# A change to a kernel

A Trainium2 kernel in raw Bass. Each change is traced through the code before it is run; then its result is given, and at the end why.

## The inputs

From the reference program:

~~~python
D_MODEL = 2048
BATCH = 1
SEQ = 256
DEPTH = 1
D_MIX = D_MODEL
SSD_WIDTH = D_MIX // 2
ATT_WIDTH = D_MIX - SSD_WIDTH
SSD_HEAD_DIM = 64
SSD_HEADS = SSD_WIDTH // SSD_HEAD_DIM
SSD_GROUPS = 2
SSD_STATE = 128
SSD_CHUNK = 128
CONV_WIDTH = 4
CONV_CH = SSD_WIDTH + 2 * SSD_GROUPS * SSD_STATE
ATT_HEAD_DIM = 64
ATT_HEADS = ATT_WIDTH // ATT_HEAD_DIM
ATT_KV_HEADS = 4
ATT_GROUP = ATT_HEADS // ATT_KV_HEADS
KV_WIDTH = ATT_KV_HEADS * ATT_HEAD_DIM
CMP_BLOCK = 32
CMP_STRIDE = 16
CMP_HIDDEN = 256
SEL_BLOCK = 64
N_SELECT = 16
WINDOW = 512
Q_BLOCK = 128
N_BRANCH = 3
ROPE_THETA = 500000.0
ROPE_DIM = ATT_HEAD_DIM // 4
D_FF = -((-8 * D_MODEL) // (3 * 256)) * 256
NORM_EPS = 1e-6
NEG_INF = -1e30
FORCE_SCORE = 1e4
IN_WIDTHS = (SSD_WIDTH, CONV_CH, SSD_HEADS, ATT_WIDTH, KV_WIDTH, KV_WIDTH, KV_WIDTH, KV_WIDTH, KV_WIDTH, KV_WIDTH, ATT_HEADS * N_BRANCH)
D_IN = sum(IN_WIDTHS)
D_MIX_2 = D_MODEL
D_FOX = D_MIX_2 // 2
D_HGRN = D_MIX_2 - D_FOX
FOX_HEADS = 8
def setup_inputs(seed=0):
    out = dict(first_inputs(seed))
    for name, value in second_inputs(seed + 1).items():
        if name != "x":
            out[name + "_2"] = value
    return out
def setup_inputs(seed=0):
    import zlib
    import numpy as np
    out = dict(_drawn_inputs(seed))
    spreads = {}
    factors = {'conv_b': 2.723,
     'cmp_pe_k': 8.0,
     'g_mix_pre_2': 2.698,
     'g_hgrn_out_2': 34.892,
     'g_mix_post_2': 32.732,
     'g_ffn_pre_2': 41.439,
     'conv_b_2': 40.329,
     'g_ffn_post_2': 187.303,
     'g_ple_in_2': 189.705,
     'g_ple_post_2': 200.0}
    for name, (base, spread) in spreads.items():
        noise = np.random.default_rng([zlib.crc32(name.encode()), seed]).standard_normal(out[name].shape)
        drawn = base * np.exp(spread * noise) if base else spread * noise
        out[name] = jnp.asarray(drawn.astype(out[name].dtype))
    for name, factor in factors.items():
        out[name] = (out[name] * factor).astype(out[name].dtype)
    return out
~~~

## The kernel

This version passes the check below. Parts that the changes do not touch are left out, as marked.

~~~python
from contextlib import ExitStack
import numpy as np
import concourse.bass as bass
from concourse import mybir
F32 = mybir.dt.float32
F32R = mybir.dt.float32r
U8 = mybir.dt.uint8
ALU = mybir.AluOpType
ACT = mybir.ActivationFunctionType
AX = mybir.AxisListType
ds = bass.ds
P = 128
TOK = 256
NT = TOK // P
D = 2048
KT = D // P
EPS = 1e-6
NEG = -1e30
SSD_W = 1024
SSD_H = 16
SSD_G = 2
CONV1 = 1536
CK1 = CONV1 // P
HD = 64
NH = 16
NKV = 4
CMP_BLOCK, CMP_STRIDE, CMP_HID = 32, 16, 256
NCMP = (TOK - CMP_BLOCK) // CMP_STRIDE + 1
ROPE_HALF = HD // 4 // 2
O_Z, O_XBC = 0, SSD_W
# ... lines 31 to 46 left out
CW = 512
SK = 2
RING = 4
# ... lines 50 to 56 left out
V_ATTN, V_FFN, V_GMIX, V_GFFN, V_GPLE, V_SSD, V_CB = 0, 16, 32, 48, 64, 80, 88
V_FIN, V_CW, V_PEK, V_PEV, V_CW2, V_CB2 = 100, 116, 164, 180, 196, 460
V_N = 548
B_DT, B_ALOG, B_DSK, B_BF, B_GO, B_N = 0, 16, 32, 48, 56, 184
# ... lines 61 to 72 left out
        end = np.arange(NCMP) * CMP_STRIDE + CMP_BLOCK - 1
# ... lines 74 to 102 left out
    out, chunk, step = {}, 0, 0
# ... lines 104 to 110 left out
def two_blocks(nc, a, upto=99):
    G, WIDTH = plan()
    NSTEP = len(WIDTH)
    ctx = ExitStack()
    with ctx:
        def at(name, shape, dt, offset):
            size = int(np.prod(shape[1:])) * (1 if dt == U8 else 4)
            assert offset % 32 == 0 and offset + size <= nc.sbuf_usable_end, (name, offset + size)
            return nc.alloc_sbuf_tensor_at(name, shape, dt, offset=offset)
# ... lines 120 to 125 left out
        H = at("H", [P, NT, D], F32, o_h)
        o_a = o_h + NT * D * 4
        AH = at("AH", [P, KT, TOK], F32R, o_a)
        AL = at("AL", [P, KT, TOK], F32R, o_a + KT * TOK * 4)
        FO = at("FO", [P, NT, D], F32, o_a)
        PH = at("PH", [P, 2, TOK], F32R, o_a + NT * D * 4)
        PL = at("PL", [P, 2, TOK], F32R, o_a + NT * D * 4 + 2048)
        JQ = at("JQ", [P, NT, CW], F32, o_a + NT * D * 4 + 4096)
        o_c = o_a + 2 * KT * TOK * 4
        C = at("C", [P, C_N], F32, o_c)
# ... lines 136 to 138 left out
        VT = at("VT", [P, V_N], F32, o_c)
        o_c += (V_N * 4 + 31) // 32 * 32
        BV = at("BV", [P, B_N], F32, o_c)
# ... lines 142 to 155 left out
        XN = at("XN", [P, NT, D], F32, o_b)
# ... lines 157 to 160 left out
        Z1 = at("Z1", [P, NT, D_IN1], F32, o_b)
        o_w = o_b + NT * D_IN1 * 4
        VR = at("VR", [P, 6, P], F32, o_w + 2 * 16384)
        W1K = at("W1K", [P, KT, CMP_HID], F32, o_w)
        W1V = at("W1V", [P, KT, CMP_HID], F32, o_w + 16384)
        XC = at("XC", [P, CK1, TOK], F32, o_w + 2 * 16384)
        XT = at("XT", [P, NT, SSD_W], F32, o_gp)
        BT = at("BT", [P, SSD_G, P], F32, o_w + 2 * 16384 + 12288)
        YOFF = at("YOFF", [P, SSD_W], F32, o_w + 21504)
        KSD = at("KSD", [P, 2, NT, NKV, 2, HD], F32, o_w + 8192)
        JUNK = at("JUNK", [P, NT, SSD_W], F32, o_w)
        YS = at("YS", [P, NT, SSD_W], F32, o_w + 2 * 16384)
# ... lines 173 to 176 left out
        KFV = at("KFV", [P, KT, 60], F32, o_w + 2 * 16384 + 3840)
        o_m = o_w + 2 * 16384 + 2 * 8192
        HK = at("HK", [P, 2, 60], F32, o_m)
        HV = at("HV", [P, 2, NKV, 4, 32], F32, o_w)
        HT_ = at("HT_", [P, 2 * CMP_HID], F32, o_w + 4096)
        RK = at("RK", [P, 4, NKV, ROPE_HALF], F32, o_w + 16384)
        KCT = at("KCT", [P, 60], F32, o_m + 512)
        W2K = at("W2K", [P, 2, 2, HD], F32, o_m + 768)
        W2V = at("W2V", [P, 2, HD], F32, o_m + 1792)
        BD = at("BD", [P, NKV, 4, HD], F32, o_w + 25600)
        SD = at("SD", [P, 16, 16], F32, o_m + 2304)
        AT = at("AT", [P, 256], F32, o_w + 30720)
        M = at("M", [P, NT, SSD_H, P], F32, o_a)
        XD = at("XD", [P, NT, SSD_W], F32, o_a + 16384)
        XS = at("XS", [P, SSD_W], F32, o_a + 24576)
        STA = at("STA", [P, SSD_G, CW], F32, o_a + 28672)
        QT = at("QT", [P, 8, TOK], F32, o_a)
        KTT = at("KTT", [P, 2, NKV, TOK], F32, o_a + 8192)
        S = at("S", [P, 2, 2, 2, TOK], F32, o_a + 16384)
        PT = at("PT", [P, 2, 2, 4, P], F32, o_a + 24576)
        SC = at("SC", [P, NT, NH, NCMP], F32, o_a + 16384)
# ... lines 198 to 229 left out
        pg = ctx.enter_context(nc.psum_tensor("pg", [P, 4, CW], F32))
        pt = ctx.enter_context(nc.psum_tensor("pt", [P, 4, CW], F32))
        def sem(name):
            return ctx.enter_context(nc.semaphore(name))
        raw_landed = [sem(f"raw_landed{i}") for i in range(RING)]
        hi_ready, lo_ready, step_used = sem("hi_ready"), sem("lo_ready"), sem("step_used")
# ... lines 236 to 241 stand in the diff
        consts_set, vec_turned, vec_ready = sem("consts_set"), sem("vec_turned"), sem("vec_ready")
        ss1, root, rstd_ready = sem("ss1"), sem("root"), sem("rstd_ready")
        sq_ready, gained = sem("sq_ready"), sem("gained")
        xn0, xn1 = sem("xn0"), sem("xn1")
        turned, a_hi, a_lo = sem("turned"), sem("a_hi"), sem("a_lo")
# ... lines 247 to 252 stand in the diff
        xt_turned, xt_a, xt_d = sem("xt_turned"), sem("xt_a"), sem("xt_d")
        dt_exp, dt_u, dt_ln, alog_exp, adt_ready = sem("dt_exp"), sem("dt_u"), sem("dt_ln"), sem("alog_exp"), sem("adt_ready")
        acum_sum, acum_ready, decay_col = sem("acum_sum"), sem("acum_ready"), sem("decay_col")
        row_sum, seg_ready, seg_exp = sem("row_sum"), sem("seg_ready"), sem("seg_exp")
        cb_sum, m_ready, xs_ready = sem("cb_sum"), sem("m_ready"), sem("xs_ready")
        yd_sum, st_sum, st_ready, yo_sum, z_silu, ys_ready = (
            sem("yd_sum"), sem("st_sum"), sem("st_ready"), sem("yo_sum"), sem("z_silu"), sem("ys_ready"))
        q_turned, q_out, cs_sum, cs_ready, cs_exp = sem("q_turned"), sem("q_out"), sem("cs_sum"), sem("cs_ready"), sem("cs_exp")
# ... lines 261 to 283 left out
        def bc(ap, *shape):
            return ap.to_broadcast([P, *shape])
        def chunks_read(eng, n):
            for t in range(NT):
                eng.wait_ge(chunk_out[t], n)
# ... lines 289 to 299 left out
        def _(sp):
            def load(dst, src, s):
# ... lines 302 to 321 stand in the diff
                    n = s + j
                    if n >= RING:
                        sp.wait_ge(lo_ready, n - RING + 1 + d)
# ... lines 325 to 330 stand in the diff
                    (wa, ca, _), (wb, cb, _) = ch[0], ch[1]
                    with sp.Fori(0, NFF) as i:
                        chunk(wa, i * CW + ca, CW, 0, S_, N, i * (2 * S_))
# ... lines 334 to 340 stand in the diff
                        chunk(*ch[c], 0, S_, N + c * S_, 0)
                elif S_ == FKT // SK:
# ... lines 343 to 358 left out
        def _(pool):
            def load(dst, src, s):
                pool.dma_start(dst, src).then_inc(s, 16)
# ... lines 362 to 383 left out
            if upto >= 2:
                chunks_read(pool, G["in1"]["C"] + 9)
                pool.wait_ge(xt_turned, 2)
# ... lines 387 to 394 stand in the diff
                    for t in range(NT):
                        x = Z1[:, t, o:o + NKV * HD].rearrange("p (h d) -> p h d", d=HD)
# ... lines 397 to 402 left out
                        pool.tensor_tensor(RK[:, 3], x1, sn, ALU.mult).then_inc(k_rot, 1)
                        n += 1
                        pool.wait_ge(k_rot, n)
                        pool.tensor_tensor(x1, RK[:, 0], RK[:, 1], ALU.subtract)
# ... lines 407 to 414 stand in the diff
                pool.wait_ge(hg_silu, 1)
# ... lines 416 to 429 left out
        def _(act):
# ... lines 431 to 434 left out
            def link(ins):
                chain[0] += 1
                ins.then_inc(act_chain, 1)
                act.wait_ge(act_chain, chain[0])
            def split(n, d=0, w=None):
                if n >= NSTEP:
                    return
                w = SK * (w or WIDTH[n])
                act.wait_ge(raw_landed[n % RING], 16 * (n // RING + 1) + d * (16 // RING))
                if n >= RING:
                    act.wait_ge(step_used, n - RING + 1 + d)
                A(whi[:, n % RING, 0:w], raw[:, n % RING, 0:w], ACT.Copy).then_inc(hi_ready, 1)
# ... lines 447 to 486 left out
            def norm(i, src, n, junk, dst):
                link(A(junk, src, ACT.Square, accum_out=SM[:, 0:1]))
                act.wait_ge(ss1, i + 1)
                A(SM[:, 2:4], SM[:, 0:2], ACT.Sqrt, scale=1.0 / n, bias=EPSC[:, 0:1]).then_inc(root, 1)
                if dst is not None:
                    act.wait_ge(rstd_ready, i + 1)
                    A(dst, src, ACT.Copy, scale=SM[:, 4:5]).then_inc(xn0, 1)
            def post_root(i):
                act.wait_ge(ss1, i + 1)
                A(SM[:, 2:4], SM[:, 0:2], ACT.Sqrt, scale=1.0 / D, bias=EPSC[:, 0:1]).then_inc(root, 1)
            def prep(p, cols, hi, c):
                for g in (2 * c, 2 * c + 1):
                    act.wait_ge(turned, p * 8 + g + 1)
                    src = pt[:, g % 4, :].rearrange("p (k n) -> p k n", k=2)
                    for k in range(2):
                        kt = 2 * g + k
                        w = cols(kt)
                        sc = 1.0 if w is None else VT[:, w:w + 1]
                        ins = A(hi[:, kt, :], src[:, k, :], ACT.Copy, scale=sc)
                    ins.then_inc(a_hi, 1)
            def behind(p, cols, hi):
                return {(c + 1, 1): lambda c=c: prep(p, cols, hi, c) for c in range(3)}
            def silu(g):
                act.wait_ge(cv_sum, g + 1)
# ... lines 511 to 516 stand in the diff
                            bias=VT[:, V_CB + kt:V_CB + kt + 1], scale=VT[:, V_CW + 3 * CK1 + kt:V_CW + 3 * CK1 + kt + 1])
                ins.then_inc(cv_first, 1)
            def z_gate():
                chunks_read(act, G["in1"]["C"] + 2)
                A(Z1[:, :, O_Z:O_Z + SSD_W], Z1[:, :, O_Z:O_Z + SSD_W], ACT.Silu).then_inc(z_silu, 1)
            def x_back():
# ... lines 523 to 526 left out
                ins.then_inc(xt_a, 1)
            def dt_exps():
                act.wait_ge(dt_u, 1)
                A(SD[:, 2:4, :], SD[:, 2:4, :], ACT.Exp, scale=-1.0).then_inc(dt_exp, 1)
                A(SD[:, 14, :], BV[:, B_ALOG:B_ALOG + 16], ACT.Exp).then_inc(alog_exp, 1)
            def dt_log():
                act.wait_ge(dt_u, 2)
                A(SD[:, 6:8, :], SD[:, 4:6, :], ACT.Ln).then_inc(dt_ln, 1)
            def decays():
# ... lines 536 to 545 stand in the diff
                act.wait_ge(hv_zero, 1)
                for m in range(2):
                    for h in range(NKV):
# ... lines 549 to 572 stand in the diff
                A(KTT[:, 0, :, :], pt[:, 0:2, :].rearrange("p b (c n) -> p (b c) n", n=TOK), ACT.Copy).then_inc(k_out, 1)
                for u in range(17):
# ... lines 575 to 582 left out
                    if u >= 1:
# ... lines 584 to 586 left out
                        A(PT[:, (u - 1) % 2, 0], bank4(0), ACT.Copy).then_inc(p_out0, 1)
# ... lines 588 to 590 left out
            def ffn(g, hooks, between):
                N, S_ = g["N"], g["S"]
# ... lines 593 to 692 left out
            def hgrn():
# ... lines 694 to 696 left out
                for l in range(8):
                    act.wait_ge(lv_diff, l + 1)
                    if l == 0:
# ... lines 700 to 703 left out
                        A(x[:, :, 3, :], x[:, :, 3, :], ACT.Exp).then_inc(lv_exp, 1)
                    elif l == 1:
# ... lines 706 to 708 left out
                        A(x[:, :, 1, :], y[:, :, 1, :], ACT.Exp).then_inc(lv_exp, 1)
                    else:
                        A(LG[l % 2][:], LG[l % 2][:], ACT.Exp).then_inc(lv_exp, 1)
                act.wait_ge(ho_sum, 1)
                sq = LG1[:].rearrange("p (t n) -> p t n", t=2)
                for t in range(NT):
# ... lines 715 to 729 stand in the diff
                (6, 4): dt_exps, (6, 6): dt_log, (7, 4): decays,
# ... lines 731 to 820 left out
        def _(dve):
# ... lines 822 to 825 left out
            def link(ins):
                chain[0] += 1
                ins.then_inc(dve_chain, 1)
                dve.wait_ge(dve_chain, chain[0])
            def split(n, d=0, w=None):
                if n >= NSTEP:
                    return
                w = SK * (w or WIDTH[n])
                dve.wait_ge(hi_ready, n + 1 + d)
                V.tensor_tensor(wlo[:, n % RING, 0:w], raw[:, n % RING, 0:w], whi[:, n % RING, 0:w].bitcast(F32),
                                ALU.subtract).then_inc(lo_ready, 1)
# ... lines 837 to 900 left out
            def norm(i, src, n, junk, dst, before=False):
                V.tensor_tensor_reduce(junk, src, src, 1.0, 0.0, ALU.mult, ALU.add, SM[:, 1:2]).then_inc(ss1, 1)
                rstd(i, n, before)
                if dst is not None:
                    V.tensor_scalar(dst, src, SM[:, 5:6], None, ALU.mult).then_inc(xn1, 1)
# ... lines 906 to 913 left out
            def prep(p, cols, hi, lo, c):
                for g in (2 * c, 2 * c + 1):
                    dve.wait_ge(a_hi, p * 8 + g + 1)
                    src = pt[:, g % 4, :].rearrange("p (k n) -> p k n", k=2)
                    for k in range(2):
                        kt = 2 * g + k
                        w = cols(kt)
                        sc = 1.0 if w is None else VT[:, w:w + 1]
                        ins = V.scalar_tensor_tensor(lo[:, kt, :], src[:, k, :], sc, hi[:, kt, :].bitcast(F32),
                                                     ALU.mult, ALU.subtract)
                    ins.then_inc(a_lo, 1)
# ... lines 925 to 962 left out
            def dt_rest():
# ... lines 964 to 973 left out
                V.tensor_tensor(dt2(2), dt2(4), bc(SD[:, 14, :].unsqueeze(1), 2, 16), ALU.mult).then_inc(adt_ready, 1)
            def x_back():
# ... lines 976 to 979 left out
                ins.then_inc(xt_d, 1)
            def a_sums():
                dve.wait_ge(acum_sum, 1)
                link(V.tensor_copy(dt2(8), pt[:, 3, 0:32].rearrange("p (t h) -> p t h", t=2)))
                link(V.tensor_copy(SD[:, 12, :], SD[:, 9, :]))
                V.tensor_tensor(SD[:, 11, :], pt[:, 3, 32:48], SD[:, 8, :], ALU.subtract).then_inc(acum_ready, 1)
# ... lines 986 to 1000 stand in the diff
                                              bc(C[:, C_NEGT:C_NEGT + P].unsqueeze(1), 4, P), ALU.add)
# ... lines 1002 to 1040 stand in the diff
            RT = XT[:, 0, 0:512].rearrange("p (a h d) -> p a h d", a=4, h=16)
            CM = XT[:, 0, 512:512 + NT * NCMP]
            CX = XT[:, 0, 600:664]
            OT = XT[:, 0, 704:960].rearrange("p (h d) -> p h d", d=HD)
# ... lines 1045 to 1051 stand in the diff
                        x1, x2 = x[:, :, 0:ROPE_HALF], x[:, :, ROPE_HALF:2 * ROPE_HALF]
                        cs = bc(C[:, C_COS + t * ROPE_HALF:C_COS + (t + 1) * ROPE_HALF].unsqueeze(1), h, ROPE_HALF)
# ... lines 1054 to 1062 left out
                dve.wait_ge(cs_sum, 1)
                sc = SC[:].rearrange("p t (h e) i -> p t e h i", e=2)
# ... lines 1065 to 1071 stand in the diff
                for t in range(NT):
                    ins = V.tensor_tensor(SC[:, t], SC[:, t], bc(CM[:, t * NCMP:(t + 1) * NCMP].unsqueeze(1), 16, NCMP), ALU.add)
# ... lines 1074 to 1076 left out
                V.tensor_tensor(flat, flat, bc(CX[:, 0:32].unsqueeze(2), 32, NCMP), ALU.subtract).then_inc(cs_ready, 1)
# ... lines 1078 to 1086 left out
                ins.then_inc(pc_ready, 1)
                dve.wait_ge(pc_turned, 1)
# ... lines 1089 to 1094 stand in the diff
                V.tensor_copy(KTT[:, 1, :, :], pt[:, 2:4, :].rearrange("p b (c n) -> p (b c) n", n=TOK)).then_inc(k_out, 1)
                dve.wait_ge(oc_out, 2)
                for u in range(18):
                    if u < 16:
                        b, t, kv = units[u]
# ... lines 1100 to 1104 left out
                        for e in range(2):
                            V.tensor_tensor(S[:, u % 2, e, :, 0:nk], pg[:, 2 * (u % 2) + e, 0:2 * nk].rearrange("p (a n) -> p a n", a=2),
                                            bc(mask.unsqueeze(1), 2, nk), ALU.add).then_inc(s_masked, 1)
                        dve.wait_ge(s_masked, 2 * u + 2)
                        link(V.tensor_reduce(NM[:, 4 * u:4 * u + 4], S[:, u % 2, :, :, 0:nk].rearrange("p e a n -> p (e a) n"), AX.X, ALU.max))
                        V.tensor_scalar(NM[:, 4 * u:4 * u + 4], NM[:, 4 * u:4 * u + 4], -HD ** -0.5, None, ALU.mult).then_inc(s_max, 1)
# ... lines 1111 to 1115 left out
                    if u >= 2:
                        v = u - 2
                        b, t, kv = units[v]
# ... lines 1119 to 1128 left out
            def ffn(g, hooks, between):
                N = g["N"]
# ... lines 1131 to 1246 left out
            def hgrn():
# ... lines 1248 to 1315 left out
                V.tensor_reduce(HN[:, 0:16], sq, AX.X, ALU.add).then_inc(hn_sq, 1)
                dve.wait_ge(hn_root, 1)
                link(V.tensor_scalar(HN[:, 32:48], HN[:, 0:16], 1.0 / P, EPS, ALU.mult, ALU.add))
                refine(HN[:, 0:16], HN[:, 32:48], HN[:, 16:32], HN[:, 48:64])
# ... lines 1320 to 1338 stand in the diff
                (10, 2): lambda: kv_flat(0), (10, 3): lambda: kv_flat(1), (10, 4): lambda: kv_flat(2), (10, 5): lambda: kv_flat(3),
            }, loop=False)
            if upto < 3: return
# ... lines 1342 to 1349 stand in the diff
            f1_in = lambda c: lambda: prep(2, lambda k: V_FFN + k, AH, AL, c)
# ... lines 1351 to 1456 left out
        def _(pe):
# ... lines 1458 to 1472 left out
            def chunk(g, c, j0=0, j1=None, dc=0, dn=0, hi=AH, lo=AL, before=None):
                C_ = g["C"] + c
                w = g["chunks"][c][2]
                for j in range(j0, g["S"] if j1 is None else j1):
                    if j == 0 and (C_ >= 2 or not isinstance(dc, int)):
                        chunks_read(pe, C_ - 1 + dc)
                    if before:
                        before(j)
                    step(g["N"] + c * g["S"] + j, dn, 2 * (C_ % 2), SK * j, w, j == 0, j == g["S"] - 1, hi, lo)
# ... lines 1482 to 1491 left out
            def first(p, src, quarter, hi, lo, g, when={0: (0, 1), 1: (2,), 3: (3,)}):
                def before(j):
                    for c in when.get(j, ()):
                        quarter(c)
                        turn(p, src, c)
                    pe.wait_ge(a_lo, p * 8 + j + 1)
                chunk(g, 0, hi=hi, lo=lo, before=before)
# ... lines 1499 to 1511 left out
            def stream(g, hooks={}, loop=True):
                n = len(g["chunks"])
                chunk(g, 1)
                loops = uniform_pairs(g)
                if loops > 2 and loop:
                    with pe.Fori(0, loops - 1) as i:
                        for c in (2, 3):
                            chunk(g, c, dc=i * 2, dn=i * (2 * g["S"]))
                    done = 2 * loops
                else:
                    done = 2
                for c in range(done, n):
                    chunk(g, c, before=lambda j: hooks.get((c, j), no)())
            def conv_turn(c):
                chunks_read(pe, G["in1"]["C"] + c + 1)
                for g in (2 * (c - 2), 2 * (c - 2) + 1):
                    if g >= 4:
                        pe.wait_ge(cv_sum, g - 3)
                    for k in range(2):
                        for t in range(NT):
                            c0 = O_XBC + (2 * g + k) * P
                            ins = tr(pt[:, g % 4, (2 * k + t) * P:(2 * k + t + 1) * P], Z1[:, t, c0:c0 + P], ident)
                    ins.then_inc(cv_turned, 1)
# ... lines 1535 to 1553 left out
            def kv_turn():
                pe.wait_ge(kv_twice, 1)
                pe.wait_ge(xt_d, 1)
# ... lines 1557 to 1563 left out
            def ssd():
                def hidden(i):
                    w, x = ((W1K, KFK), (W1V, KFV))[i]
                    for k in range(KT):
                        ins = mm(pt[0:60, 0, i * CMP_HID:(i + 1) * CMP_HID], x[:, k, :], w[:, k, :], start=k == 0, stop=k == KT - 1)
                    return ins
                def rows(t):
# ... lines 1571 to 1593 stand in the diff
                for h in range(NKV):
                    for m in range(2):
# ... lines 1596 to 1632 stand in the diff
                for t in range(NT):
# ... lines 1634 to 1651 left out
                for i in range(2):
                    for kv in range(NKV):
                        for t in range(NT):
                            src = KSD[:, i, t, kv].rearrange("p a d -> p (a d)")
                            c0 = (kv % 2) * TOK + t * P
# ... lines 1657 to 1818 left out
            def hgrn():
# ... lines 1820 to 1850 left out
                for h in range(8):
                    v = [Z2[:, t, O2_HI + h * P:O2_HI + (h + 1) * P] for t in range(NT)]
                    c0 = (h % 4) * P
                    mm(ho_banks(0)[:, h // 4, c0:c0 + P], HS[:, 0, h, :], v[0], start=True, stop=True)
                    mm(ho_banks(1)[:, h // 4, c0:c0 + P], HX[:, h, :], v[0], start=True, stop=False)
# ... lines 1856 to 1872 stand in the diff
            if upto < 4: return
# ... lines 1874 to 1876 left out
            pe.wait_ge(xn0, 1)
# ... lines 1878 to 1950 left out
~~~

## The check

Each version is built for the chip and then run in the instruction-level simulator with its race detector on. The run must end, and the outputs must be finite and agree with the reference within bounds. A version can fail by a data race, a semaphore race, a deadlock, NaN or inf, wrong values, a read of memory that it has not written, or a refusal by the build. The simulator fills memory that was never written with NaN and refuses most reads of bytes that still belong to an earlier tile.

## Change 1, to the kernel above

~~~diff
--- before.py
+++ after.py
@@ -236,6 +236,7 @@
         chunk_out = [sem("chunk_out0"), sem("chunk_out1")]
         dve_chain, act_chain = sem("dve_chain"), sem("act_chain")
         x_landed = [sem(f"x_landed{c}") for c in range(4)]
+        attn_landed = sem("attn_landed")
         ident_landed, const_landed, vec_landed = sem("ident_landed"), sem("const_landed"), sem("vec_landed")
         bc_landed, cmpw_landed, gain_landed = sem("bc_landed"), sem("cmpw_landed"), sem("gain_landed")
         out_landed = sem("out_landed")
@@ -247,6 +248,8 @@
         h_ready, h_block = sem("h_ready"), sem("h_block")
         kv_twice, k_twice = sem("kv_twice"), sem("k_twice")
         kc_turned, kflat, hid_sum, hid_act = sem("kc_turned"), sem("kflat"), sem("hid_sum"), sem("hid_act")
+        xd_ready, yo_added = sem("xd_ready"), sem("yo_added")
+        yd_read, yo_read = sem("yd_read"), sem("yo_read")
         hv_zero, hid_turned, k_rot = sem("hv_zero"), sem("hid_turned"), sem("k_rot")
         cmp_sum, cmp_kv = sem("cmp_sum"), sem("cmp_kv")
         cv_turned, cv_first, cv_sum, cv_act = sem("cv_turned"), sem("cv_first"), sem("cv_sum"), sem("cv_act")
@@ -302,20 +305,8 @@
                 sp.dma_start(dst, src).then_inc(s, 16)
             x = a["x"][0].rearrange("(t p) d -> p t d", p=P)
             load(C[:, C_ID:C_ID + P], a["consts"][:, C_ID:C_ID + P], ident_landed)
-            load(H[:, :, 0:CW], x[:, :, 0:CW], x_landed[0])
-            rows = lambda w, r: w.rearrange("(r p) -> r p", p=P)
-            r0 = 0
-            for w in ("attn_norm_w", "ffn_norm_w", "g_mix_pre_2", "g_ffn_pre_2", "g_ple_in_2", "ssd_norm_w", "conv_b", "final_norm_w"):
-                n = a[w].shape[-1] // P
-                load(VR[r0:r0 + n, 0, :], rows(a[w][0] if w != "final_norm_w" else a[w], n), vec_landed)
-                r0 += n
-            load(VR[0:48, 1, :], a["conv_w"][0].rearrange("j (r p) -> (j r) p", p=P), vec_landed)
-            load(VR[48:64, 1, :], a["cmp_pe_k"][0].rearrange("(t l) d -> t (l d)", l=2), vec_landed)
-            load(VR[64:80, 1, :], a["cmp_pe_v"][0].rearrange("(t l) d -> t (l d)", l=2), vec_landed)
-            for j in range(3):
-                load(VR[0:88, 2 + j, :], rows(a["conv_w_2"][0, j], 88), vec_landed)
-            load(VR[0:88, 5, :], rows(a["conv_b_2"][0], 88), vec_landed)
-            for c in range(1, 4):
+            load(VR[0:16, 0, :], a["attn_norm_w"][0].rearrange("(r p) -> r p", p=P), attn_landed)
+            def load_x(c):
                 load(H[:, :, c * CW:(c + 1) * CW], x[:, :, c * CW:(c + 1) * CW], x_landed[c])
             def chunk(w, c0, width, j0, j1, s, d):
                 for j in range(j0, j1):
@@ -325,6 +316,25 @@
                     src = a[w][0, j * SK * P:(j + 1) * SK * P, ds(c0, width)].rearrange("(k p) n -> p k n", p=P)
                     dst = raw[:, n % RING, 0:SK * width].rearrange("p (k n) -> p k n", k=SK)
                     load(dst, src, raw_landed[n % RING])
+            for j in range(RING):
+                if j % 2 == 0:
+                    load_x(j // 2)
+                chunk("w_in", 0, CW, j, j + 1, 0, 0)
+            load_x(2)
+            load_x(3)
+            def vectors():
+                rows = lambda w, n: w.rearrange("(r p) -> r p", p=P)
+                r0 = 16
+                for w in ("ffn_norm_w", "g_mix_pre_2", "g_ffn_pre_2", "g_ple_in_2", "ssd_norm_w", "conv_b", "final_norm_w"):
+                    n = a[w].shape[-1] // P
+                    load(VR[r0:r0 + n, 0, :], rows(a[w][0] if w != "final_norm_w" else a[w], n), vec_landed)
+                    r0 += n
+                load(VR[0:48, 1, :], a["conv_w"][0].rearrange("j (r p) -> (j r) p", p=P), vec_landed)
+                load(VR[48:64, 1, :], a["cmp_pe_k"][0].rearrange("(t l) d -> t (l d)", l=2), vec_landed)
+                load(VR[64:80, 1, :], a["cmp_pe_v"][0].rearrange("(t l) d -> t (l d)", l=2), vec_landed)
+                for j in range(3):
+                    load(VR[0:88, 2 + j, :], rows(a["conv_w_2"][0, j], 88), vec_landed)
+                load(VR[0:88, 5, :], rows(a["conv_b_2"][0], 88), vec_landed)
             for name, g in G.items():
                 ch, S_, N = g["chunks"], g["S"], g["N"]
                 if name in ("ffn1", "ffn2"):
@@ -334,7 +344,9 @@
                         chunk(wb, i * CW + cb, CW, 0, S_, N + S_, i * (2 * S_))
                 elif name in ("in1", "in2"):
                     n = len(ch) - 2
-                    chunk(ch[0][0], 0, CW, 0, S_, N, 0)
+                    chunk(ch[0][0], 0, CW, RING if name == "in1" else 0, S_, N, 0)
+                    if name == "in1":
+                        vectors()
                     with sp.Fori(0, n - 1) as i:
                         chunk(ch[0][0], i * CW + CW, CW, 0, S_, N + S_, i * S_)
                     for c in (n, n + 1):
@@ -387,8 +399,17 @@
                 twice(KVD[:, 0], O_KC)
                 twice(KVD[:, 1], O_VC).then_inc(kv_twice, 1)
             if upto >= 3:
-                pool.wait_ge(hid_sum, 1)
-                pool.memset(HV[:], 0.0).then_inc(hv_zero, 1)
+                pool.wait_ge(step_used, G["in1"]["end"])
+                pool.wait_ge(xt_a, 1)
+                pool.wait_ge(xt_d, 1)
+                pool.wait_ge(decay_col, 1)
+                heads = lambda x: x.rearrange("p (h d) -> p h d", d=HD)
+                for t in range(NT):
+                    pool.tensor_tensor(heads(XD[:, t, :]), heads(XT[:, t, :]), bc(SD[:, t, :].unsqueeze(2), 16, HD), ALU.mult)\
+                        .then_inc(xd_ready, 1)
+                pool.wait_ge(xd_ready, 1)
+                pool.tensor_tensor(heads(XS[:]), heads(XD[:, 0, :]), bc(SD[:, 11, :].unsqueeze(2), 16, HD), ALU.mult)\
+                    .then_inc(xs_ready, 1)
                 chunks_read(pool, G["out1"]["C"])
                 n = 0
                 for o in (O_KS, O_KW):
@@ -407,8 +428,16 @@
                         pool.tensor_tensor(x2, RK[:, 2], RK[:, 3], ALU.add).then_inc(k_rot, 1)
                         n += 1
                         pool.wait_ge(k_rot, n)
+                pool.wait_ge(hid_sum, 1)
+                pool.memset(HV[:], 0.0).then_inc(hv_zero, 1)
                 twice(KSD[:, 0], O_KS)
                 twice(KSD[:, 1], O_KW).then_inc(k_twice, 1)
+                pool.wait_ge(yo_read, 2)
+                pool.tensor_tensor(YS[:, 1, :], YS[:, 1, :], YOFF[:], ALU.add).then_inc(yo_added, 1)
+                pool.wait_ge(z_silu, 1)
+                pool.tensor_tensor(YS[:, 0, :], YS[:, 0, :], Z1[:, 0, O_Z:O_Z + SSD_W], ALU.mult).then_inc(ys_ready, 1)
+                pool.wait_ge(yo_added, 1)
+                pool.tensor_tensor(YS[:, 1, :], YS[:, 1, :], Z1[:, 1, O_Z:O_Z + SSD_W], ALU.mult).then_inc(ys_ready, 1)
             if upto >= 10:
                 pool.wait_ge(f_lo, NFF)
                 load(GP[:], a["final_norm_w"].partition_broadcast(P), gain_landed)
@@ -511,6 +540,7 @@
                 A(XC[:, 2 * g:2 * g + 2, :], XC[:, 2 * g:2 * g + 2, :], ACT.Silu).then_inc(cv_act, 1)
             def conv_tap(g):
                 act.wait_ge(cv_turned, g + 1)
+                act.wait_ge(vec_ready, 4)
                 for k in range(2):
                     kt = 2 * g + k
                     ins = A(XC[:, kt, :], pt[:, g % 4, k * TOK:(k + 1) * TOK], ACT.Identity,
@@ -536,10 +566,14 @@
                 act.wait_ge(acum_ready, 1)
                 A(SD[:, 11:13, :], SD[:, 11:13, :], ACT.Exp).then_inc(decay_col, 1)
             def ssd():
+                act.wait_ge(seg_ready, 1)
+                A(M[:, 0, :, :], M[:, 0, :, :], ACT.Exp).then_inc(seg_exp, 1)
+                act.wait_ge(st_sum, 1)
+                A(STA[:], pt[:, 1:3, :], ACT.Copy).then_inc(st_ready, 1)
+                act.wait_ge(seg_ready, 2)
+                A(M[:, 1, :, :], M[:, 1, :, :], ACT.Exp).then_inc(seg_exp, 1)
                 act.wait_ge(hid_sum, 1)
                 A(HT_[0:60, :], pt[0:60, 0, :], ACT.Silu).then_inc(hid_act, 1)
-                act.wait_ge(seg_ready, 1)
-                A(M[:, 0, :, :], M[:, 0, :, :], ACT.Exp).then_inc(seg_exp, 1)
                 act.wait_ge(hid_turned, 1)
                 hid = pt[:, 1, 0:256].rearrange("p (b c) -> p b c", c=64)
                 A(HK[:], hid[:, 0:2, 0:60], ACT.Copy).then_inc(hid_act, 1)
@@ -549,24 +583,20 @@
                         x = hid[:, 2 + m, h * NCMP:(h + 1) * NCMP].unsqueeze(1).to_broadcast([P, 4, NCMP])
                         ins = A(HV[:, m, h, :, 0:NCMP], x, ACT.Copy)
                 ins.then_inc(hid_act, 1)
-                act.wait_ge(seg_ready, 2)
-                A(M[:, 1, :, :], M[:, 1, :, :], ACT.Exp).then_inc(seg_exp, 1)
                 act.wait_ge(cmp_sum, 1)
                 A(KCT[:], pt[:, 1, 256:316], ACT.Copy).then_inc(cmp_kv, 1)
-                act.wait_ge(st_sum, 1)
-                A(STA[:], pg[:, 0:2, :], ACT.Copy).then_inc(st_ready, 1)
-                act.wait_ge(ys_ready, 1)
-                norm(1, YS[:, 0, :], SSD_W, JUNK[:, 0, :], YS[:, 0, :])
             def nsa():
                 A(AT[:, 0:96].rearrange("p (t g) -> p t g", t=2), Z1[:, :, O_GATE:O_GATE + 48], ACT.Sigmoid).then_inc(gates, 1)
                 act.wait_ge(q_turned, 1)
-                A(QT[:, 0:4, :], pt[:, 0:2, :].rearrange("p b (c n) -> p (b c) n", n=TOK), ACT.Copy).then_inc(q_out, 1)
+                A(QT[:, 0:4, :], pg[:, 0:2, :].rearrange("p b (c n) -> p (b c) n", n=TOK), ACT.Copy).then_inc(q_out, 1)
                 act.wait_ge(cs_ready, 1)
                 A(SC[:], SC[:], ACT.Exp).then_inc(cs_exp, 1)
                 act.wait_ge(pc_turned, 1)
                 A(PCT[:, 0], bank4(0), ACT.Copy).then_inc(pct_ready, 1)
                 act.wait_ge(oc_sum, 1)
                 A(YA[:, 0, :].rearrange("p (b n) -> p b n", b=2), pg[:, 2:4, :], ACT.Copy).then_inc(oc_out, 1)
+                act.wait_ge(ys_ready, 2)
+                norm(1, YS[:, 0, :], SSD_W, JUNK[:, 0, :], YS[:, 0, :])
                 act.wait_ge(q_turned, 2)
                 A(QT[:, 0:4, :], pg[:, 0:2, :].rearrange("p b (c n) -> p (b c) n", n=TOK), ACT.Copy).then_inc(q_out, 1)
                 act.wait_ge(k_turned, 1)
@@ -715,15 +745,17 @@
                     A(sq[:, t].rearrange("p (b n) -> p b n", b=2), ho_banks(t), ACT.Square).then_inc(ho_out, 1)
                 act.wait_ge(hn_sq, 1)
                 A(HN[:, 16:32], HN[:, 0:16], ACT.Sqrt, scale=1.0 / P, bias=EPSC[:, 0:1]).then_inc(hn_root, 1)
-            for n in range(RING):
-                split(n)
+            pre0 = lambda c: lambda: prep(0, lambda k: V_ATTN + k, AH, c)
             act.wait_ge(consts_set, 2)
-            act.wait_ge(vec_ready, 3)
-            pre0 = lambda c: lambda: prep(0, lambda k: V_ATTN + k, AH, c)
+            split(0)
+            act.wait_ge(vec_ready, 1)
             pre0(0)()
+            split(1)
+            split(2)
             pre0(1)()
+            split(3)
             stream(G["in1"], evac_copy(Z1, G["in1"], SM[:, 4:5]), {
-                (0, 1): pre0(2), (0, 2): pre0(3), (0, 4): lambda: norm(0, H[:, 0, :], D, XN[:, 0, :], None),
+                (0, 1): pre0(2), (0, 3): pre0(3), (0, 5): lambda: norm(0, H[:, 0, :], D, XN[:, 0, :], None),
                 (3, 1): lambda: (conv_tap(0), conv_tap(1)), (3, 3): lambda: (silu(0), silu(1)), (3, 5): z_gate,
                 (4, 1): lambda: (conv_tap(2), conv_tap(3)), (4, 3): lambda: (silu(2), silu(3)),
                 (5, 1): lambda: (conv_tap(4), conv_tap(5)), (5, 3): lambda: (silu(4), silu(5)), (5, 5): x_back,
@@ -986,15 +1018,7 @@
             def ssd():
                 dve.wait_ge(xt_a, 1)
                 dve.wait_ge(xt_d, 1)
-                for t in range(NT):
-                    ins = V.tensor_tensor(XD[:, t, :].rearrange("p (h d) -> p h d", d=HD),
-                                          XT[:, t, :].rearrange("p (h d) -> p h d", d=HD),
-                                          bc(SD[:, t, :].unsqueeze(2), 16, HD), ALU.mult)
-                link(ins)
-                dve.wait_ge(decay_col, 1)
-                V.tensor_tensor(XS[:].rearrange("p (h d) -> p h d", d=HD), XD[:, 0, :].rearrange("p (h d) -> p h d", d=HD),
-                                bc(SD[:, 11, :].unsqueeze(2), 16, HD), ALU.mult).then_inc(xs_ready, 1)
-                for t in range(NT):
+                def segments(t):
                     dve.wait_ge(row_sum, t + 1)
                     for b in range(4):
                         ins = V.tensor_tensor(M[:, t, 4 * b:4 * b + 4, :], pg[:, b, :].rearrange("p (h n) -> p h n", h=4),
@@ -1002,39 +1026,39 @@
                     link(ins)
                     V.tensor_tensor(M[:, t, :, :], M[:, t, :, :], bc(SD[:, 8 + t, :].unsqueeze(2), 16, P), ALU.subtract)\
                         .then_inc(seg_ready, 1)
-                dve.wait_ge(cb_sum, 1)
-                for t in range(NT):
+                def decayed(t):
                     dve.wait_ge(seg_exp, t + 1)
                     for g in range(SSD_G):
                         cb = pt[:, 3, (2 * t + g) * P:(2 * t + g + 1) * P]
                         ins = V.tensor_tensor(M[:, t, 8 * g:8 * g + 8, :], M[:, t, 8 * g:8 * g + 8, :], bc(cb.unsqueeze(1), 8, P),
                                               ALU.mult)
                     ins.then_inc(m_ready, 1)
+                segments(0)
+                dve.wait_ge(cb_sum, 1)
+                decayed(0)
+                segments(1)
+                decayed(1)
+                dve.wait_ge(hid_sum, 1)
+                for t in range(NT):
+                    ins = V.tensor_tensor(YS[:, t, :].rearrange("p (h d) -> p h d", d=HD),
+                                          XT[:, t, :].rearrange("p (h d) -> p h d", d=HD),
+                                          bc(BV[:, B_DSK:B_DSK + 16].unsqueeze(2), 16, HD), ALU.mult)
+                link(ins)
+                for t in range(NT):
+                    dve.wait_ge(yd_sum, t + 1)
+                    for b in range(2):
+                        x = YS[:, t, b * CW:(b + 1) * CW]
+                        ins = V.tensor_tensor(x, pg[:, 2 * t + b, :], x, ALU.add)
+                    ins.then_inc(yd_read, 1)
+                dve.wait_ge(yo_sum, 1)
+                for b in range(2):
+                    V.tensor_tensor(YOFF[:, b * CW:(b + 1) * CW].rearrange("p (h d) -> p h d", d=HD),
+                                    pt[:, 3 * b, :].rearrange("p (h d) -> p h d", d=HD),
+                                    bc(SD[:, 12, 8 * b:8 * b + 8].unsqueeze(2), 8, HD), ALU.mult).then_inc(yo_read, 1)
                 dve.wait_ge(cmp_sum, 1)
                 for h in range(NKV):
                     V.tensor_tensor(BD[:, h, :, :], bc(pt[:, 2, h * HD:(h + 1) * HD].unsqueeze(1), 4, HD),
                                     bc(C[:, C_BLK:C_BLK + 4].unsqueeze(2), 4, HD), ALU.mult).then_inc(cmp_kv, 1)
-                for t in range(NT):
-                    ins = V.tensor_tensor(YS[:, t, :].rearrange("p (h d) -> p h d", d=HD),
-                                          XT[:, t, :].rearrange("p (h d) -> p h d", d=HD),
-                                          bc(BV[:, B_DSK:B_DSK + 16].unsqueeze(2), 16, HD), ALU.mult)
-                link(ins)
-                for t in range(NT):
-                    dve.wait_ge(yd_sum, t + 1)
-                    for b in range(2):
-                        x = YS[:, t, b * CW:(b + 1) * CW]
-                        ins = V.tensor_tensor(x, pt[:, 2 * t + b, :], x, ALU.add)
-                dve.wait_ge(yo_sum, 1)
-                for b in range(2):
-                    ins = V.tensor_tensor(YOFF[:, b * CW:(b + 1) * CW].rearrange("p (h d) -> p h d", d=HD),
-                                          pg[:, 2 + b, :].rearrange("p (h d) -> p h d", d=HD),
-                                          bc(SD[:, 12, 8 * b:8 * b + 8].unsqueeze(2), 8, HD), ALU.mult)
-                link(ins)
-                link(V.tensor_tensor(YS[:, 1, :], YS[:, 1, :], YOFF[:], ALU.add))
-                dve.wait_ge(z_silu, 1)
-                V.tensor_tensor(YS[:], YS[:], Z1[:, :, O_Z:O_Z + SSD_W], ALU.mult).then_inc(ys_ready, 1)
-                dve.wait_ge(ys_ready, 1)
-                norm(1, YS[:, 1, :], SSD_W, JUNK[:, 1, :], YS[:, 1, :])
             units = [(b, t, kv) for b in range(2) for t in range(NT) for kv in range(NKV)]
             NM = AT[:, 96:160]
             SUM = AT[:, 160:224]
@@ -1045,7 +1069,7 @@
             def nsa():
                 V.memset(PC[:], 0.0)
                 dve.wait_ge(q_turned, 1)
-                V.tensor_copy(QT[:, 4:8, :], pt[:, 2:4, :].rearrange("p b (c n) -> p (b c) n", n=TOK)).then_inc(q_out, 1)
+                V.tensor_copy(QT[:, 4:8, :], pg[:, 2:4, :].rearrange("p b (c n) -> p (b c) n", n=TOK)).then_inc(q_out, 1)
                 for o, h in ((O_Q, NH),):
                     for t in range(NT):
                         x = Z1[:, t, o:o + h * HD].rearrange("p (h d) -> p h d", d=HD)
@@ -1065,7 +1089,7 @@
                 for t in range(NT):
                     mask = C[:, C_CMP + t * NCMP:C_CMP + (t + 1) * NCMP]
                     for e in range(2):
-                        ins = V.scalar_tensor_tensor(sc[:, t, e], pg[:, e, t * 128:t * 128 + 128].rearrange("p (h i) -> p h i", i=16)[:, :, 0:NCMP],
+                        ins = V.scalar_tensor_tensor(sc[:, t, e], pt[:, 3 * e, t * 128:t * 128 + 128].rearrange("p (h i) -> p h i", i=16)[:, :, 0:NCMP],
                                                      HD ** -0.5, bc(mask.unsqueeze(1), 8, NCMP), ALU.mult, ALU.mult)
                 link(ins)
                 link(V.tensor_scalar(CM[:], C[:, C_CMP:C_CMP + NT * NCMP], 1.0, 1e30, ALU.subtract, ALU.mult))
@@ -1089,6 +1113,8 @@
                 V.tensor_copy(PCT[:, 1], bank4(1)).then_inc(pct_ready, 1)
                 dve.wait_ge(oc_sum, 1)
                 V.tensor_copy(YA[:, 1, :].rearrange("p (b n) -> p b n", b=2), pt[:, 2:4, :]).then_inc(oc_out, 1)
+                dve.wait_ge(ys_ready, 2)
+                norm(1, YS[:, 1, :], SSD_W, JUNK[:, 1, :], YS[:, 1, :])
                 dve.wait_ge(q_turned, 2)
                 V.tensor_copy(QT[:, 4:8, :], pg[:, 2:4, :].rearrange("p b (c n) -> p (b c) n", n=TOK)).then_inc(q_out, 1)
                 dve.wait_ge(k_turned, 1)
@@ -1320,19 +1346,24 @@
                 link(V.tensor_tensor(HN[:, 0:16], HN[:, 0:16], HN[:, 48:64], ALU.mult))
                 V.tensor_tensor(y, y, bc(HN[:, 0:16].unsqueeze(2), 16, P), ALU.mult).then_inc(yg_ready, 1)
             dve.wait_ge(vec_turned, 1)
-            V.tensor_copy(VT[:, 0:196], pg[:, 0, 0:196]).then_inc(vec_ready, 1)
-            V.tensor_copy(VT[:, 196:V_N], pg[:, 1, 0:V_N - 196]).then_inc(vec_ready, 1)
-            dve.wait_ge(vec_ready, 2)
-            g = VT[:, V_GMIX:V_GMIX + KT]
-            V.tensor_tensor(g, g, VT[:, V_FIN:V_FIN + KT], ALU.mult).then_inc(vec_ready, 1)
-            for n in range(RING):
-                split(n)
+            V.tensor_copy(VT[:, 0:16], pg[:, 0, 0:16]).then_inc(vec_ready, 1)
+            dve.wait_ge(vec_ready, 1)
+            def vectors():
+                dve.wait_ge(vec_turned, 2)
+                V.tensor_copy(VT[:, 16:196], pt[:, 0, 16:196]).then_inc(vec_ready, 1)
+                V.tensor_copy(VT[:, 196:V_N], pt[:, 1, 0:V_N - 196]).then_inc(vec_ready, 1)
+                dve.wait_ge(vec_ready, 3)
+                g = VT[:, V_GMIX:V_GMIX + KT]
+                V.tensor_tensor(g, g, VT[:, V_FIN:V_FIN + KT], ALU.mult).then_inc(vec_ready, 1)
             pre0 = lambda c: lambda: prep(0, lambda k: V_ATTN + k, AH, AL, c)
-            dve.wait_ge(vec_ready, 3)
+            split(0)
             pre0(0)()
+            split(1)
+            split(2)
             pre0(1)()
+            split(3)
             stream(G["in1"], evac_copy(Z1, G["in1"], True), {
-                (0, 1): pre0(2), (0, 2): pre0(3), (0, 4): lambda: norm(0, H[:, 1, :], D, XN[:, 1, :], None),
+                (0, 1): pre0(2), (0, 3): pre0(3), (0, 5): lambda: norm(0, H[:, 1, :], D, XN[:, 1, :], None), (2, 2): vectors,
                 (3, 1): lambda: conv(0), (3, 2): lambda: conv(1), (4, 1): lambda: conv(2), (4, 2): lambda: conv(3),
                 (5, 1): lambda: conv(4), (5, 2): lambda: conv(5), (6, 1): x_back,
                 (6, 3): dt_abs, (6, 5): dt_plus, (6, 7): dt_rest, (7, 3): a_sums,
@@ -1342,8 +1373,6 @@
             dve.wait_ge(step_used, G["in1"]["end"])
             ssd()
             if upto < 4: return
-            dve.wait_ge(yo_sum, 1)
-            dve.wait_ge(xn0, 1)
             nsa()
             if upto < 5: return
             mix1 = lambda c: lambda: prep(1, lambda k: V_SSD + k if k < 8 else None, OH1, OL1, c)
@@ -1571,23 +1600,41 @@
                     for h in range(SSD_H):
                         ins = mm(pg[:, h // 4, (h % 4) * P:(h % 4 + 1) * P], bc(SD[:, 2 + t, h:h + 1], P), tri, start=True, stop=True)
                     ins.then_inc(row_sum, 1)
-                pe.wait_ge(cmpw_landed, 80)
+                chunks_read(pe, G["out1"]["C"])
                 pe.wait_ge(kflat, 4)
-                hidden(0)
-                chunks_read(pe, G["out1"]["C"])
                 rows(0)
-                hidden(1).then_inc(hid_sum, 1)
                 for t in range(NT):
                     for g in range(SSD_G):
                         ins = mm(pt[:, 3, (2 * t + g) * P:(2 * t + g + 1) * P], XC[:, 8 + g, t * P:(t + 1) * P],
                                  XC[:, 10 + g, t * P:(t + 1) * P], start=True, stop=True)
                 ins.then_inc(cb_sum, 1)
+                pe.wait_ge(cmpw_landed, 80)
+                hidden(0)
+                pe.wait_ge(seg_ready, 1)
+                rows(1)
+                pe.wait_ge(xs_ready, 1)
+                for g in range(SSD_G):
+                    ins = mm(pt[:, 1 + g, :], BT[:, g, :], XS[:, g * CW:(g + 1) * CW], start=True, stop=True)
+                ins.then_inc(st_sum, 1)
+                hidden(1).then_inc(hid_sum, 1)
+                pe.wait_ge(seg_ready, 2)
+                pe.wait_ge(xd_ready, 2)
+                def diagonal(t):
+                    pe.wait_ge(m_ready, t + 1)
+                    for h in range(SSD_H):
+                        ins = mm(pg[:, 2 * t + h // 8, (h % 8) * HD:(h % 8 + 1) * HD], M[:, t, h, :], XD[:, t, h * HD:(h + 1) * HD],
+                                 start=True, stop=True)
+                    ins.then_inc(yd_sum, 1)
+                diagonal(0)
                 pe.wait_ge(hid_act, 1)
+                pe.wait_ge(st_ready, 1)
                 for i in range(4):
                     ins = tr(pt[:, 1, i * 64:i * 64 + 60], HT_[0:60, i * P:(i + 1) * P], C[0:60, 0:60])
                 ins.then_inc(hid_turned, 1)
-                pe.wait_ge(seg_ready, 1)
-                rows(1)
+                diagonal(1)
+                for g in range(SSD_G):
+                    ins = mm(pt[:, 3 * g, :], XC[:, 10 + g, P:TOK], STA[:, g, :], start=True, stop=True)
+                ins.then_inc(yo_sum, 1)
                 pe.wait_ge(hid_act, 3)
                 for m in range(2):
                     mm(pt[:, 1, 256:316], W2K[:, m].rearrange("p a d -> p (a d)"), HK[:, m, :], start=m == 0, stop=m == 1)
@@ -1596,37 +1643,23 @@
                         ins = mm(pt[:, 2, h * HD:(h + 1) * HD], HV[:, m, h].rearrange("p g i -> p (g i)"), W2V[:, m, :],
                                  start=m == 0, stop=m == 1)
                 ins.then_inc(cmp_sum, 1)
-                pe.wait_ge(xs_ready, 1)
-                pe.wait_ge(seg_ready, 2)
-                for g in range(SSD_G):
-                    ins = mm(pg[:, g, :], BT[:, g, :], XS[:, g * CW:(g + 1) * CW], start=True, stop=True)
-                ins.then_inc(st_sum, 1)
-                pe.wait_ge(cmp_kv, 5)
-                for t in range(NT):
-                    pe.wait_ge(m_ready, t + 1)
-                    for h in range(SSD_H):
-                        ins = mm(pt[:, 2 * t + h // 8, (h % 8) * HD:(h % 8 + 1) * HD], M[:, t, h, :], XD[:, t, h * HD:(h + 1) * HD],
-                                 start=True, stop=True)
-                    ins.then_inc(yd_sum, 1)
-                pe.wait_ge(st_ready, 1)
-                for g in range(SSD_G):
-                    ins = mm(pg[:, 2 + g, :], XC[:, 10 + g, P:TOK], STA[:, g, :], start=True, stop=True)
-                ins.then_inc(yo_sum, 1)
             units = [(b, t, kv) for b in range(2) for t in range(NT) for kv in range(NKV)]
             def nsa():
-                pe.wait_ge(ys_ready, 1)
+                pe.wait_ge(yd_read, 2)
                 for h in range(8):
                     for t in range(NT):
-                        ins = tr(pt[:, h // 2, (h % 2) * TOK + t * P:(h % 2) * TOK + (t + 1) * P],
+                        ins = tr(pg[:, h // 2, (h % 2) * TOK + t * P:(h % 2) * TOK + (t + 1) * P],
                                  Z1[:, t, O_Q + h * P:O_Q + (h + 1) * P], ident)
                 ins.then_inc(q_turned, 1)
                 pe.wait_ge(q_out, 2)
+                pe.wait_ge(yo_read, 2)
+                pe.wait_ge(cmp_kv, 5)
                 for t in range(NT):
                     for h in range(NH):
                         e, kv = h % 2, h // 4
                         pr = slice(64 * e, 64 * e + 64)
                         c0 = t * 128 + (h // 2) * 16
-                        ins = mm(pg[:, e, c0:c0 + NCMP], QT[pr, h // 2, t * P:(t + 1) * P], KCT[pr, kv * NCMP:(kv + 1) * NCMP],
+                        ins = mm(pt[:, 3 * e, c0:c0 + NCMP], QT[pr, h // 2, t * P:(t + 1) * P], KCT[pr, kv * NCMP:(kv + 1) * NCMP],
                                  start=True, stop=True)
                 ins.then_inc(cs_sum, 1)
                 pe.wait_ge(pc_ready, 1)
@@ -1856,17 +1889,20 @@
                     ins = mm(ho_banks(1)[:, h // 4, c0:c0 + P], HS[:, 1, h, :], v[1], start=False, stop=True)
                 ins.then_inc(ho_sum, 1)
             pe.wait_ge(ident_landed, 16)
-            pe.wait_ge(vec_landed, 15 * 16)
-            tr(pg[:, 0, 0:116], VR[0:116, 0, :], C[0:116, 0:116])
-            tr(pg[:, 0, 116:196], VR[0:80, 1, :], C[0:80, 0:80])
-            for j in range(4):
-                ins = tr(pg[:, 1, 88 * j:88 * j + 88], VR[0:88, 2 + j, :], C[0:88, 0:88])
-            ins.then_inc(vec_turned, 1)
+            pe.wait_ge(attn_landed, 16)
+            tr(pg[:, 0, 0:16], VR[0:16, 0, :], C[0:16, 0:16]).then_inc(vec_turned, 1)
+            def vectors():
+                pe.wait_ge(vec_landed, 14 * 16)
+                tr(pt[:, 0, 0:116], VR[0:116, 0, :], C[0:116, 0:116])
+                tr(pt[:, 0, 116:196], VR[0:80, 1, :], C[0:80, 0:80])
+                for j in range(4):
+                    ins = tr(pt[:, 1, 88 * j:88 * j + 88], VR[0:88, 2 + j, :], C[0:88, 0:88])
+                ins.then_inc(vec_turned, 1)
             def x_quarter(c):
                 pe.wait_ge(x_landed[c], 16)
-            pe.wait_ge(vec_ready, 3)
-            first(0, h_tiles, x_quarter, AH, AL, G["in1"])
-            stream(G["in1"], {(3, 1): lambda: conv_turn(2), (4, 1): lambda: conv_turn(3), (5, 1): lambda: conv_turn(4),
+            pe.wait_ge(vec_ready, 1)
+            first(0, h_tiles, x_quarter, AH, AL, G["in1"], {0: (0,), 2: (1,), 4: (2,), 6: (3,)})
+            stream(G["in1"], {(2, 1): vectors, (3, 1): lambda: conv_turn(2), (4, 1): lambda: conv_turn(3), (5, 1): lambda: conv_turn(4),
                               (5, 4): x_back0, (6, 1): x_back1, (7, 2): a_sums, (10, 1): kv_turn}, loop=False)
             if upto < 3: return
             ssd()
~~~

### Trace

1. Hunks in diff order.
 - Semaphores: `attn_landed`, `xd_ready`, `yo_added`, `yd_read`, `yo_read` are added.
 - SP: only `attn_norm_w` is loaded first (into `VR[0:16, 0]`). The first four steps of `w_in` interleave with x quarters, and the other vectors go into `vectors()` after chunk 0.
 - Pool: computes `XD` and `XS`, rotates keys through `RK`, and now takes `pool.wait_ge(hid_sum, 1)` after the rotation. It then does the `HV` memset, the `KSD` copies and the `YS` add and gating.
 - ACT: `conv_tap` waits for `vec_ready` 4; `ssd` is reordered with `STA` read from pt 1:3; queries come from pg; `norm(1)` moves into `nsa`; the start-up splits are spread out.
 - DVE: `XD`/`XS` removed, `segments`/`decayed` interleaved, `YS` from pg, `YOFF` from pt banks 0 and 3, `norm(1)` moved, `vectors` at hook (2, 2).
 - PE: `ssd` reordered, `hidden(1)` late, diagonals in pg, `nsa` transposes in pg, scores in pt 0 and 3, `vectors` at (2, 1) in pt 0 and 1.

2. Start-up. Does any wait form a cycle? SP issues x quarter 0, step 0, step 1, x quarter 1, steps 2 and 3, then quarters 2 and 3. None of these has `n >= RING`, so none waits. PE waits `attn_landed` 16, transposes 16 columns, and `vec_turned` becomes 1; DVE makes `vec_ready` 1. In `first`, j=0 turns quarter 0 and waits `a_lo` 1; j=2 turns quarter 1; j=4 turns quarter 2 into banks 0 and 1 (g = 4, 5), when `a_lo` 4 has already been awaited; j=6 turns quarter 3 after `a_lo` 6. ACT and DVE prepare quarters 0 and 1 up front, and 2 and 3 in hooks (0, 1) and (0, 3). The chain advances.

3. Late vectors. The deferred loads count 7 + 3 + 3 + 1 = 14, matching `14 * 16`. Rows 0:16 of `VR[:, 0]` landed under `attn_landed`, so `VR[0:116, 0]` is written before the second transpose. pt banks 0 and 1 are free: the last prep readers were g = 4, 5, and PE waited up to `a_lo` 8 in chunk 0. `vec_ready` goes 1, 2, 3, 4, and `conv_tap` waits 4 before using `V_CB` and `V_CW`. This closes.

4. PSUM in PE `ssd`. `rows(1)` refills pg after `wait_ge(seg_ready, 1)`. State sums go to pt 1 and 2, the CB products sit in pt 3, and the hidden layer is in pt 0. Diagonals go to pg after `seg_ready` 2. Hidden transposes into pt 1 wait for `st_ready` 1. `yo` writes pt 0 and 3 after `hid_act` 1 and after `diagonal(1)`'s `m_ready` 2, which the second `decayed` raises once bank 3 is read. The `cmp` sums in pt 1 and 2 wait for `hid_act` 3. In `nsa`, pg is refilled after `yd_read` 2, and pt 0 and 3 after `yo_read` 2. No bank conflict appears.

5. Cycle check. PE needs `xs_ready` 1 before the state sums; Pool raises it after `step_used`, `xt_a`, `xt_d` and `decay_col`, none of which depends on PE's `ssd`. ACT waits `st_sum` between the two exponentials, and PE reaches `st_sum` needing only `seg_ready` 1 and `xs_ready`. DVE's `decayed(1)` needs `seg_exp` 2, which needs `st_sum`. No cycle. ACT's `HV` copies need `hv_zero`, which Pool gives after `hid_sum`; PE has passed `hid_sum` by then.

6. `XD` and `XS` on Pool: `XD` spans o_a+16384 to o_a+24576, `XS` the next 4096, over the `AH`/`AL` area. `pool.wait_ge(step_used, G["in1"]["end"])` frees that area, and `xd_ready` 1 guards the read of `XD[:, 0]`. Operands are SBUF only, so Pool may touch them. PE waits for `xd_ready` 2 before the diagonals. Closed.

7. The moved `hid_sum` wait. Previously Pool did `pool.wait_ge(hid_sum, 1)`, then the memset, then the rotation. What else did that wait protect? The overlays of the o_w area:
 - `W1K` is o_w to o_w+16384 (16 × 256 × 4 bytes).
 - `W1V` is o_w+16384 to o_w+32768.
 - `HV` is o_w to o_w+4096, and `KSD` is o_w+8192 to o_w+16384: both inside `W1K`, and both still after the wait.
 - `RK` is `at("RK", [P, 4, NKV, ROPE_HALF], F32, o_w + 16384)`: 4 × 4 × 8 × 4 = 512 bytes, the first 512 of `W1V`.
 So `RK` covers `W1V[:, 0, 0:128]` on all partitions.

8. Is a write of `RK` ordered after the read of `W1V`? The reader is `hidden(1)`: `w, x = ((W1K, KFK), (W1V, KFV))[i]`, then `mm(..., x[:, k, :], w[:, k, :], ...)`, whose k = 0 matmul reads exactly those columns. On PE it now comes after `rows(1)`, `pe.wait_ge(xs_ready, 1)` and two state matmuls, and only its end raises `hid_sum`. On Pool, after the instruction that raises `xs_ready`, come `chunks_read(pool, G["out1"]["C"])` and the rotation, whose writes of `RK` end in each trip with `pool.tensor_tensor(RK[:, 3], x1, sn, ALU.mult).then_inc(k_rot, 1)`. `chunks_read` of that count is already satisfied before PE's `rows(0)`, since PE waits for the same count there. The waits on `k_rot` are Pool's own.

9. Could another edge close it? The loop's printed waits are on `k_rot` only; a few lines in its middle, which form x1, x2 and the other products, are left out, and nothing in the diff adds a wait there. `xs_ready` points the wrong way: it lets PE start towards `hidden(1)` at the same moment Pool goes on to the rotation. First trip (o = `O_KS`, t = 0) writes `RK[:, 0]` to `RK[:, 3]`; the last trip (`O_KW`, t = 1) writes them again; all four may come before `hid_sum`. The Trainium skill's overview says engines run in parallel and unsynchronised access to the same memory is a real hazard. Nothing orders this write against the read.

10. The rest of the overlays. `YOFF` (o_w+21504) and `BD` (o_w+25600) also lie in `W1V`, but DVE writes them after `dve.wait_ge(hid_sum, 1)`. `HT_` is written by ACT after `hid_sum`. `YS` overlaps `KFV` (o_w+36608) but is written after the same DVE wait. `JUNK` is used after `ys_ready` 2, past Pool's own work. `ys_ready` receives two increments from one engine and is awaited at 2, so there is no semaphore race.

11. Weighing. Start-up, banks and waits close. The fault is the Pool write of `RK` over `W1V` before `hid_sum`, with `hidden(1)` still to read. It could also spoil the hidden values, but the race detector meets the unordered accesses first. The forecast is a data race between Pool's rotation and PE's `hidden(1)`.

Verdict before the run: it fails with a data race (chance of passing: 5 in 100).

### Result

The version failed with a data race.

~~~text
RaceCondition: Single-core race (core 0)
WRITE(RK_93) without proper synchronization with prior op WRITE(W1V_77) that updates cmpw_landed to 32, but this WRITE only waited on cmpw_landed >= 0. The prior op is SDMA packets on SWDGE queue 0 (qPoolDynamic) engines 0,1,2,3,4,5,6,7,8,9,10,11,12,13,14,15 (#9 on engine 0).
Prior Instruction I-1619 :  PL DMACopy out=[dt.float32@W1V_77_set:[[4096, 128], [256, 16], [1, 256]]] in=[dt.float32@cmp_w1_v_set:[[256, 128], [32768, 16], [1, 256]]] queue=qPoolDynamic mode=Copy oob_is_err=True cce_op=AluOpType.bypass single_packet=False ant_dge_precooked=False  update:S[cmpw_landed]+=16
Current Instruction I-1652 :  PL TensorTensor wait:S[chunk_out1]>=11 out=[dt.float32@RK_93_set:[[128, 128], [1, 32]]] in=[dt.float32@Z1_74_set+4112:[[10368, 128], [64, 4], [1, 8]], dt.float32@C_59_set+798:[[834, 128], [0, 4], [1, 8]]] op=AluOpType.mult 
~~~

## Trying a fix

Steps 7 to 9 found this. The message names the same `RK_93` over `W1V_77`, paired with the `cmpw_landed` DMA instead of PE's `hidden(1)`. Pool's wait for `hid_sum` before the rotation orders both, since PE waits for `cmpw_landed` 80 before the hidden matmuls.

~~~diff
--- before.py
+++ after.py
@@ -412,4 +412,5 @@
                     .then_inc(xs_ready, 1)
                 chunks_read(pool, G["out1"]["C"])
+                pool.wait_ge(hid_sum, 1)
                 n = 0
                 for o in (O_KS, O_KW):
@@ -429,5 +430,4 @@
                         n += 1
                         pool.wait_ge(k_rot, n)
-                pool.wait_ge(hid_sum, 1)
                 pool.memset(HV[:], 0.0).then_inc(hv_zero, 1)
                 twice(KSD[:, 0], O_KS)
~~~

With `hid_sum` awaited before the first `RK` write, both the weight load and the reads of `W1V` lie behind it; the `HV` and `KSD` writes stay behind it too. No cycle appears: PE needs `xs_ready` for `hid_sum`, and Pool raises that earlier. `hv_zero` still follows the rotation, as in the failing version. The remaining risk is a second fault in the wide reordering of PSUM banks and overlays, some of whose readers are left out. Chance of passing: 85 in 100.

The patched version passed the check.

The patched version passed in the simulator, which confirms that Pool's wait for `hid_sum` ahead of the rotation removes the reported race; it was not run on a chip. The patch cures the fault. It gives up the overlap of Pool's rotation with PE's `hidden(1)`, while the rest of the change stays. Placing `RK` outside the `W1V` bytes would be another place to mend.

## Why change 1 failed

The deciding rule is that an overlay may be written only after the earlier DMA into its bytes has landed and their last reader has finished. Before the change, `pool.wait_ge(hid_sum, 1)` ahead of the rotation carried both to Pool. That Pool itself issued the load is no order: the Trainium skill's DMA page names the full count of the completion semaphore as what shows that the data has landed.

A chip could be harmed too: `hidden(1)` may read the rotation's products as weights, and the overview page calls unsynchronised access a real hazard (not run).

The trace in hindsight. Steps 7 to 9 decided it: the moved `hid_sum` wait, and `RK` inside `W1V`. The cause is right, but the pair is not the one reported. Step 11 forecasts a race "between Pool's rotation and PE's `hidden(1)`"; the message names I-1652 against I-1619, the DMA that writes `W1V`. Step 7 asked what else the wait protected, yet no step mentions `cmpw_landed`, whose arrival reached Pool only through `hid_sum`. Step 5 is false in saying that PE reaches `st_sum` "needing only `seg_ready` 1 and `xs_ready`": the diff prints `chunks_read`, `kflat` 4 and `pe.wait_ge(cmpw_landed, 80)` ahead of it as well. Step 8 is loose too: the k = 0 matmul reads all 256 columns of `w[:, 0, :]`, of which `RK` covers the first 128. The read by `hidden(1)` is unordered as well, by the printed lines; no message reports it. Step 9 admitted left-out lines in the loop; I-1652, whose printed wait is on `chunk_out1`, settles that its product had no such guard. The patched version passed, so the start-up, bank and cycle steps raised no failure in the simulator.

To carry over. When a wait moves past an instruction, list everything it ordered for the buffer written there, the landing of the buffer's earlier DMA as well as its last reader, and compute which overlays that write touches.
